# A change to a kernel

A Trainium2 kernel in Tile. Each change is traced through the code before it is run; then its result is given, and at the end why.

## The inputs

From the reference program:

~~~python
D_MODEL = 1024
BATCH = 1
SEQ = 256
DEPTH = 2
ATT_HEAD_DIM = 64
ATT_HEADS = D_MODEL // ATT_HEAD_DIM
ATT_WIDTH = ATT_HEADS * ATT_HEAD_DIM
ROT_DIM = ATT_HEAD_DIM // 4
ROPE_THETA = 500000.0
MOBA_BLOCK = 256
MOBA_TOPK = 3
MOBA_Q_CHUNK = 16
SSM_EXPAND = 2
D_INNER = SSM_EXPAND * D_MODEL
SSM_HEAD_DIM = 64
SSM_HEADS = D_INNER // SSM_HEAD_DIM
SSM_GROUPS = 8
SSM_STATE = 128
SSM_CONV = 4
SSM_CHUNK = 256
XBC_DIM = D_INNER + 2 * SSM_GROUPS * SSM_STATE
D_FF = 4 * D_MODEL
ALPHA = (2 * DEPTH) ** 0.25
BETA = (8 * DEPTH) ** -0.25
LN_EPS = 1e-5
RMS_EPS = 1e-5
IN_SPLITS = (ATT_WIDTH, ATT_WIDTH, ATT_WIDTH, D_INNER, XBC_DIM, SSM_HEADS, D_MODEL, D_MODEL)
IN_WIDTH = sum(IN_SPLITS)
kernel_name = 'moba_ssd_gated_hybrid_deepnorm'
_drawn_inputs = setup_inputs
def setup_inputs(seed: int = 0) -> dict:
    key = jax.random.key(seed)
    ks = jax.random.split(key, 20)
    f32 = jnp.float32
    def nrm(k, shape, scale):
        return jax.random.normal(k, shape, f32) * scale
    x = jax.random.normal(ks[0], (BATCH, SEQ, D_MODEL), f32)
    start = jax.random.randint(ks[1], (BATCH, 1), 0, 1024)
    positions = (start + jnp.arange(SEQ)[None, :]).astype(jnp.int32)
    ln1_g = 1.0 + nrm(ks[2], (DEPTH, D_MODEL), 0.02)
    ln1_b = nrm(ks[3], (DEPTH, D_MODEL), 0.02)
    w_in = nrm(ks[4], (DEPTH, D_MODEL, IN_WIDTH), D_MODEL ** -0.5)
    conv_w = nrm(ks[5], (DEPTH, SSM_CONV, XBC_DIM), SSM_CONV ** -0.5)
    conv_b = nrm(ks[6], (DEPTH, XBC_DIM), 0.01)
    u = jax.random.uniform(ks[7], (DEPTH, SSM_HEADS), f32)
    dt0 = jnp.exp(u * (math.log(0.1) - math.log(0.001)) + math.log(0.001))
    dt_bias = dt0 + jnp.log(-jnp.expm1(-dt0))
    a_log = jnp.log(jax.random.uniform(ks[8], (DEPTH, SSM_HEADS), f32, 1.0, 16.0))
    d_skip = 1.0 + nrm(ks[9], (DEPTH, SSM_HEADS), 0.1)
    ssm_norm_w = 1.0 + nrm(ks[10], (DEPTH, D_INNER), 0.02)
    w_attn_proj = nrm(ks[11], (DEPTH, ATT_WIDTH, D_MODEL), BETA * ATT_WIDTH ** -0.5)
    w_ssm_proj = nrm(ks[12], (DEPTH, D_INNER, D_MODEL), BETA * D_INNER ** -0.5)
    w_out = nrm(ks[13], (DEPTH, D_MODEL, D_MODEL), BETA * D_MODEL ** -0.5)
    ln2_g = 1.0 + nrm(ks[14], (DEPTH, D_MODEL), 0.02)
    ln2_b = nrm(ks[15], (DEPTH, D_MODEL), 0.02)
    w_up = nrm(ks[16], (DEPTH, D_MODEL, D_FF), D_MODEL ** -0.5)
    w_down = nrm(ks[17], (DEPTH, D_FF, D_MODEL), BETA * D_FF ** -0.5)
    return {'x': x, 'positions': positions, 'ln1_g': ln1_g, 'ln1_b': ln1_b, 'w_in': w_in,
            'conv_w': conv_w, 'conv_b': conv_b, 'dt_bias': dt_bias, 'a_log': a_log,
            'd_skip': d_skip, 'ssm_norm_w': ssm_norm_w, 'w_attn_proj': w_attn_proj,
            'w_ssm_proj': w_ssm_proj, 'w_out': w_out, 'ln2_g': ln2_g, 'ln2_b': ln2_b,
            'w_up': w_up, 'w_down': w_down}
def setup_inputs(seed=0):
    import zlib
    import numpy as np
    out = dict(_drawn_inputs(seed))
    spreads = {}
    factors = {'conv_b': 8.0, 'd_skip': 5.714, 'ssm_norm_w': 22.735, 'w_attn_proj': 3.102}
    for name, (base, spread) in spreads.items():
        noise = np.random.default_rng([zlib.crc32(name.encode()), seed]).standard_normal(out[name].shape)
        drawn = base * np.exp(spread * noise) if base else spread * noise
        out[name] = __import__('jax').numpy.asarray(drawn.astype(out[name].dtype))
    for name, factor in factors.items():
        out[name] = (out[name] * factor).astype(out[name].dtype)
    return out
~~~

## The kernel

This version passes the check below. Parts that the changes do not touch are left out, as marked.

~~~python
import math
from collections import defaultdict
from contextlib import ExitStack
import numpy as np
import concourse.bass as bass
import concourse.tile as tile
from concourse import mybir
from concourse._compat import with_exitstack
F32 = mybir.dt.float32
F32R = mybir.dt.float32r
I32 = mybir.dt.int32
AF = mybir.ActivationFunctionType
OP = mybir.AluOpType
D = 1024
S = 256
DEPTH = 2
ALPHA = float(np.float32((2 * DEPTH) ** 0.25))
EPS = 1e-5
NEG = -1.0e30
KD = D // 128
CHUNK = 512
NP = 32 * 5 + 16 + 16
HALVES = 185
HALF = 1024
KF = 32
SLOTS = 370
LATE = 79
U_BUFS = 31
Y_BUFS = 4
LOAD_AHEAD = 8
LOW_AHEAD = 4
START = -10
WARM = 10
SS0, SS_STRIDE = 72, 6.75
SS_AT = tuple(int(SS0 + SS_STRIDE * (2 * g + 1)) + 6 for g in range(8))
AT_S = (98, 111, 118, 125, 132, 138, 145, 152)
AT_V = (111, 125, 132, 138, 145, 152, 159, 165)
def _bcast_rows(ap, offset, n):
    return bass.AP(tensor=ap.tensor, offset=ap.offset + offset, ap=[[0, 128], [1, n]])
def _two_pi_pieces(n, bits):
    rest = 2.0 * math.pi
    out = []
    for _ in range(n):
        if rest == 0.0:
            break
        e = math.floor(math.log2(abs(rest)))
        q = 2.0 ** (e - bits + 1)
        p = round(rest / q) * q
        out.append(p)
        rest -= p
    return out
@with_exitstack
def trunk(ctx: ExitStack, tc: tile.TileContext, x, xT, pos, w, pch, hp, lnp, out):
    nc = tc.nc
    PSUM = bass.MemoryType.PSUM
    consts = ctx.enter_context(tc.tile_pool(name="consts", bufs=1))
    sb = ctx.enter_context(tc.tile_pool(name="sb", bufs=1))
    ps = ctx.enter_context(tc.tile_pool(name="ps", bufs=1, space=PSUM))
    dram = ctx.enter_context(tc.tile_pool(name="dram", bufs=1, space=bass.MemoryType.DRAM))
    ctx.enter_context(tc.manual_schedule())
    slots = {}
# ... lines 62 to 65 left out
    W = {}
    def at(s, fn, *a, **k):
        steps[int(s)].append(lambda: fn(*a, **k))
    busy = set()
    def res(s):
        s = int(s)
        while s in busy:
            s += 1
        busy.add(s)
        return s
    def u_tile(name, dt=F32, shape=(128, 2, CHUNK)):
        return sb.tile(list(shape), dt, name=name, tag="u", bufs=U_BUFS)
    def new_acc(name):
        return ps.tile([128, CHUNK], F32, name=name, tag="acc", bufs=4)
    def new_yav(name):
        return ps.tile([128, CHUNK], F32, name=name, tag="yav", bufs=2)
    def new_tmp(name):
        return ps.tile([128, CHUNK], F32, name=name, tag="tmp", bufs=2)
    raws = {}
    HALVED = ((0, 0), (0, 1), (0, 2))
    def pieces(key, only=None):
        if key not in HALVED:
            return (slice(0, HALF),)
        both = (slice(0, 512), slice(512, HALF))
        return both if only is None else both[only:only + 1]
    def load_half(key, only=None):
        L, h = key
        if key not in raws:
            raws[key] = u_tile(f"raw{L}_{h}", shape=(128, HALF))
        for c in (slice(0, HALF),) if only is None else pieces(key, only):
            nc.sync.dma_start(out=raws[key][:, c], in_=w[L * HALVES + h, :, c])
    def high_half(key, only=None):
        L, h = key
        if key not in W:
            W[key] = u_tile(f"whi{L}_{h}", F32R, (128, HALF))
        for c in pieces(key, only):
            nc.scalar.copy(out=W[key][:, c], in_=raws[key][:, c])
    def low_half(key):
        L, h = key
        lo = u_tile(f"wlo{L}_{h}", F32R, (128, HALF))
        raw = raws.pop(key)
        for c in pieces(key):
            nc.vector.tensor_tensor(out=lo[:, c], in0=raw[:, c], in1=W[key][:, c].bitcast(F32), op=OP.subtract)
        W[key] = (W[key], lo)
    def need(L, h, s, early=None):
        low = s - LOW_AHEAD if early is None else early
        lows[low].append((L, h))
        highs[low - 2].append((L, h))
        loads[low - 2 - LOAD_AHEAD].append((L, h))
    def mm3(o, xh, xl, wh, wl, first, last):
        nc.tensor.matmul(o, xh, wh, start=first, stop=False)
        nc.tensor.matmul(o, xh, wl, start=False, stop=False)
        nc.tensor.matmul(o, xl, wh, start=False, stop=last)
    def cols(base, L, h0, src, alloc, nk=KD, outer_from=None, quiet=False):
        g = {}
        outer_from = nk if outer_from is None else outer_from
        def slot(pairs):
            if "o" not in g:
                g["o"] = alloc()
            for low in range(2):
                for t, k in pairs:
                    wt, c = W[L, h0 + k // 2][low], (k % 2) * CHUNK
                    xh, xl, kk = src(k)
                    for j, x in enumerate((xh, xl)[:2 - low]):
                        nc.tensor.matmul(g["o"][t], x[:, kk, t * 128:t * 128 + 128], wt[:, c:c + CHUNK],
                                         start=(k == 0 and not low and not j), stop=(k == nk - 1 and low == 1))
        s = base
        for k in range(0, outer_from):
            if k % 2 == 0:
                need(L, h0 + k // 2, s)
            slots[s] = (slot, [(0, k), (1, k)])
            s += 1
        for t in range(2):
            for k in range(outer_from, nk, 2):
                if t == 0:
                    need(L, h0 + k // 2, s, base - 12 + k if quiet else None)
                slots[s] = (slot, [(t, k), (t, k + 1)])
                s += 1
        return g
    def acc_pair(name):
        def f():
            f.tile = [new_acc(name + "a"), new_acc(name + "b")]
            return f.tile
        return f
    def yav_pair(name):
        def f():
            f.tile = [new_yav(name + "a"), new_yav(name + "b")]
            return f.tile
        return f
    def rows(base, L, h0, k0, accs, src, outer=False):
        def one(t, n, k):
            wh, wl = W[L, h0 + k - k0]
            xh, xl, kk = src(k)
            mm3(accs()[n, t], xh[:, kk, t * 128:t * 128 + 128], xl[:, kk, t * 128:t * 128 + 128],
                wh[:, n * CHUNK:n * CHUNK + CHUNK], wl[:, n * CHUNK:n * CHUNK + CHUNK], k == 0, k == KF - 1)
        def slot(todo):
            for a in todo:
                one(*a)
# ... lines 164 to 177 left out
    ident = consts.tile([128, 128], F32, name="ident")
# ... lines 179 to 181 left out
    cmask = consts.tile([128, 384], F32, name="cmask")
    amask = consts.tile([128, 256], F32, name="amask")
    mhalf = consts.tile([128, 8], F32, name="mhalf")
    ones = consts.tile([128, 128], F32R, name="ones")
    def late_consts():
        nc.gpsimd.memset(cmask, 1.0)
        nc.gpsimd.memset(amask, 0.0)
        for c in (0, 256):
            nc.gpsimd.affine_select(out=cmask[:, c:c + 128], in_=cmask[:, c:c + 128], pattern=[[1, 128]],
                                    compare_op=OP.is_ge, fill=0.0, base=0, channel_multiplier=-1)
        nc.gpsimd.affine_select(out=amask[:, 128:256], in_=amask[:, 128:256], pattern=[[-1, 128]],
                                compare_op=OP.is_ge, fill=NEG, base=0, channel_multiplier=1)
        nc.gpsimd.memset(mhalf, -0.5)
        nc.vector.tensor_scalar(out=ones, in0=ident, scalar1=0.0, scalar2=1.0, op0=OP.mult, op1=OP.add)
# ... lines 196 to 199 left out
    x_tok = consts.tile([128, 2, D], F32, name="x_tok")
    def new_x(name):
        both = sb.tile([128, KD, 2, S], F32R, name=name, tag="xhl", bufs=1)
        return both[:, :, 0, :], both[:, :, 1, :], both
    X = {}
    X[0] = new_x("x0")
    xraw = {}
    def load_x(j):
        a, n = ((0, 1), (1, 1), (2, 2), (4, 2), (6, 2))[j]
        t = u_tile(f"xraw{j}", shape=(128, n, S))
        nc.sync.dma_start(out=t, in_=xT[:, a:a + n, :])
        xraw[a] = t
    def split_x(k, n):
        src = xraw[k]
        hi, lo = (X[0][i][:, k:k + n, :] for i in range(2))
        nc.scalar.copy(out=hi, in_=src)
        nc.vector.tensor_tensor(out=lo, in0=src, in1=hi.bitcast(F32), op=OP.subtract)
    def load_x_tok():
        nc.sync.dma_start(out=x_tok, in_=x.rearrange("(t p) d -> p t d", p=128))
    cos2 = consts.tile([128, 2, 16], F32, name="cos2")
    sin2 = consts.tile([128, 2, 16], F32, name="sin2")
    R = {}
    def rope_load():
        R["posi"] = consts.tile([128, 2], I32, name="posi")
        nc.gpsimd.dma_start(out=R["posi"], in_=pos)
        R["invf"] = consts.tile([128, 8], F32, name="invf")
        for j in range(8):
            nc.gpsimd.memset(R["invf"][:, j:j + 1], float(np.float32(500000.0 ** (-2.0 * j / 16.0))))
        for n in ("ang", "nrev"):
            R[n] = consts.tile([128, 2, 8], F32, name=n)
    def rope_angles():
        posf = consts.tile([128, 2], F32, name="posf")
        ang, nrev, MAGIC = R["ang"], R["nrev"], 12582912.0
        nc.vector.tensor_copy(posf, R["posi"])
        for t in range(2):
            nc.vector.tensor_scalar(out=ang[:, t, :], in0=R["invf"], scalar1=posf[:, t:t + 1], scalar2=None,
                                    op0=OP.mult)
        nc.vector.tensor_scalar(out=nrev, in0=ang, scalar1=1.0 / (2.0 * math.pi), scalar2=MAGIC,
                                op0=OP.mult, op1=OP.add)
        nc.vector.tensor_scalar(out=nrev, in0=nrev, scalar1=MAGIC, scalar2=None, op0=OP.subtract)
    def rope_reduce(a, b):
        ang, nrev = R["ang"], R["nrev"]
        for p in _two_pi_pieces(8, 6)[a:b]:
            nc.vector.scalar_tensor_tensor(out=ang, in0=nrev, scalar=-p, in1=ang, op0=OP.mult, op1=OP.add)
    def rope_sin():
        ang = R["ang"]
        nc.vector.tensor_scalar(out=ang, in0=ang, scalar1=3.1415925, scalar2=-3.1415925, op0=OP.min, op1=OP.max)
        nc.scalar.activation(sin2[:, :, 8:16], ang, AF.Sin)
    def rope_cos():
        ang, nrev = R["ang"], R["nrev"]
        nc.vector.tensor_scalar(out=sin2[:, :, 0:8], in0=sin2[:, :, 8:16], scalar1=-1.0, scalar2=None, op0=OP.mult)
        nc.vector.scalar_tensor_tensor(out=nrev, in0=ang, scalar=-1.0, in1=ang, op0=OP.mult, op1=OP.min)
        nc.vector.tensor_scalar(out=nrev, in0=nrev, scalar1=math.pi / 2, scalar2=None, op0=OP.add)
        for h in range(2):
            nc.scalar.activation(cos2[:, :, 8 * h:8 * h + 8], nrev, AF.Sin)
    def split_psum(s, hi, lo, src):
        nc.scalar.copy(out=hi, in_=src)
        if s is None:
            nc.vector.tensor_tensor(out=lo, in0=src, in1=hi.bitcast(F32), op=OP.subtract)
            return
        at(s, lambda: nc.vector.tensor_tensor(out=lo, in0=src, in1=hi.bitcast(F32), op=OP.subtract))
    def new_T(name):
        return (u_tile(name + "h", F32R, (128, 4, S)), u_tile(name + "l", F32R, (128, 4, S)))
    def transpose_half(s, dst, src, t, j, name):
        tp = new_tmp(name).rearrange("p (k s) -> p k s", k=4)
        for k in range(4):
            nc.tensor.transpose(tp[:, k, :], src[:, k * 128:k * 128 + 128], ident)
        split_psum(s, dst[0][:, j:j + 4, t * 128:t * 128 + 128], dst[1][:, j:j + 4, t * 128:t * 128 + 128], tp)
    def transpose_pair(src, c, name):
        tp = new_tmp(name).rearrange("p (k s) -> p k s", k=2)
        for k in range(2):
            for t in range(2):
                nc.tensor.transpose(tp[:, k, t * 128:t * 128 + 128],
                                    src[:, t, c + k * 128:c + k * 128 + 128], ident)
        return tp
    def rstd_of(dst, src, n):
        nc.gpsimd.tensor_tensor(out=dst, in0=src, in1=mhalf[:, 0:n], op=OP.pow)
    class Norm:
        def __init__(self, name, mix, gb, xn):
            self.name, self.mix, self.gb, self.xn = name, mix, gb, xn
            self.st, self.mv = {}, {}
        def part(self, t, n, bn=True):
            if n == 0:
                self.st[t] = sb.tile([128, 2, 6], F32, name=f"{self.name}st{t}", tag="st", bufs=3)
                self.mv[t] = sb.tile([128, 5], F32, name=f"{self.name}mv{t}", tag="mv", bufs=3)
            xs = x_tok[:, t, n * CHUNK:n * CHUNK + CHUNK]
            nc.vector.scalar_tensor_tensor(out=xs, in0=xs, scalar=ALPHA, in1=self.mix(n, t),
                                           op0=OP.mult, op1=OP.add)
            if bn:
                self.bn(t, n)
        def bn(self, t, n):
            nc.vector.bn_stats(out=self.st[t][:, n, :], in_=x_tok[:, t, n * CHUNK:n * CHUNK + CHUNK])
        def stats(self, t):
            mv = self.mv[t]
            nc.vector.bn_aggr(out=mv[:, 0:2], in_=self.st[t])
            nc.vector.tensor_scalar(out=mv[:, 2:3], in0=mv[:, 1:2], scalar1=EPS, scalar2=None, op0=OP.add)
            rstd_of(mv[:, 3:4], mv[:, 2:3], 1)
        def scale(self, t, ns=(0, 1)):
            mv, gb = self.mv[t], self.gb()
            for n in ns:
                xs = x_tok[:, t, n * CHUNK:n * CHUNK + CHUNK]
                nc.vector.scalar_tensor_tensor(out=xs, in0=xs, scalar=mv[:, 0:1], in1=gb[n][:, 0, :],
                                               op0=OP.subtract, op1=OP.mult)
                nc.vector.scalar_tensor_tensor(out=xs, in0=xs, scalar=mv[:, 3:4], in1=gb[n][:, 1, :],
                                               op0=OP.mult, op1=OP.add)
        def scale_aside(self, t, n):
            mv, gb = self.mv[t], self.gb()
            xs = x_tok[:, t, n * CHUNK:n * CHUNK + CHUNK]
            nc.vector.scalar_tensor_tensor(out=mv[:, 4:5], in0=mv[:, 0:1], scalar=-1.0, in1=mv[:, 3:4],
                                           op0=OP.mult, op1=OP.mult)
            nc.scalar.activation(xs, xs, AF.Identity, scale=mv[:, 3:4], bias=mv[:, 4:5])
            nc.gpsimd.tensor_tensor(out=xs, in0=xs, in1=gb[n][:, 0, :], op=OP.mult)
            nc.gpsimd.tensor_tensor(out=xs, in0=xs, in1=gb[n][:, 1, :], op=OP.add)
            nc.sync.dma_start(out=out[t * 128:t * 128 + 128, n * CHUNK:n * CHUNK + CHUNK], in_=xs)
        def centre(self, t, n):
            xs = x_tok[:, t, n * CHUNK:n * CHUNK + CHUNK]
            nc.vector.scalar_tensor_tensor(out=xs, in0=xs, scalar=self.mv[t][:, 0:1], in1=self.gb()[n][:, 0, :],
                                           op0=OP.subtract, op1=OP.mult)
        def last(self, t, n, eng):
            xs = x_tok[:, t, n * CHUNK:n * CHUNK + CHUNK]
            nc.vector.scalar_tensor_tensor(out=xs, in0=xs, scalar=self.mv[t][:, 3:4], in1=self.gb()[n][:, 1, :],
                                           op0=OP.mult, op1=OP.add)
            eng.dma_start(out=out[t * 128:t * 128 + 128, n * CHUNK:n * CHUNK + CHUNK], in_=xs)
        def turn(self, t, n):
            transpose_half(None, X[self.xn], x_tok[:, t, n * CHUNK:n * CHUNK + CHUNK], t, 4 * n,
                           f"{self.name}x{t}{n}")
    def load_ln(dst, L, which):
        for n in range(2):
            g = u_tile(f"ln{L}{which}{n}")
            for j in range(2):
                nc.gpsimd.dma_start(out=g[:, j, :], in_=_bcast_rows(
                    lnp, ((L * 2 + which) * 2 + j) * D + n * CHUNK, CHUNK))
            dst.append(g)
    def plan_layer(L):
        B = L * SLOTS
        P = {}
        def load_params():
            P["pc"] = sb.tile([128, NP], F32, name=f"pc{L}", tag="pc", bufs=2)
            nc.gpsimd.dma_start(out=P["pc"], in_=pch[L])
            P["hp"] = sb.tile([128, 2, 32], F32, name=f"hpt{L}", tag="hpt", bufs=2)
            nc.gpsimd.dma_start(out=P["hp"], in_=bass.AP(tensor=hp.tensor, offset=hp.offset + L * 64,
                                                         ap=[[0, 128], [32, 2], [1, 32]]))
        at(B - 40 if L else 1, load_params)
        busy.update(B + v + i for v in AT_S for i in range(2))
        xsrc = lambda k: (X[2 * L][0], X[2 * L][1], k)
        def gemm_ct(o, h, half):
            wh, wl = W[L, h]
            for i in range(4):
                k, c = 4 * half + i, (4 * half + i) * 128
                xh, xl, kk = xsrc(k)
                a, b = wh[:, c:c + 128], wl[:, c:c + 128]
                nc.tensor.matmul(o, a, xh[:, kk, :], start=(k == 0), stop=False)
                nc.tensor.matmul(o, a, xl[:, kk, :], start=False, stop=False)
                nc.tensor.matmul(o, b, xh[:, kk, :], start=False, stop=(k == KD - 1))
        def gemm_ct2(o, h, half, src, k0=None, nh=1):
            wh, wl = W[L, h]
            k0 = 4 * half if k0 is None else k0
            end = k0 + 4 == 8 * nh
            def both():
                for i in range(4):
                    x2, kk = src(k0 + i)
                    nc.tensor.matmul(o, wh[:, (4 * half + i) * 128:(4 * half + i) * 128 + 128],
                                     x2[:, kk].rearrange("p j s -> p (j s)"), start=(k0 + i == 0),
                                     stop=(end and i == 3))
            def left():
                for i in range(4):
                    x2, kk = src(k0 + i)
                    nc.tensor.matmul(o[:, 0:S], wl[:, (4 * half + i) * 128:(4 * half + i) * 128 + 128],
                                     x2[:, kk, 0, :], start=False, stop=False)
            for f in (left, both) if k0 % 8 == 4 else (both, left):
                f()
        def take_right(out, o):
            nc.scalar.copy(out=out, in_=o[:, S:2 * S])
        def add_left(out, o):
            nc.vector.tensor_tensor(out=out, in0=o[:, 0:S], in1=out, op=OP.add)
        def dt_slot(half):
            if half == 0:
                P["dtp"] = new_acc(f"dtp{L}")
            gemm_ct(P["dtp"][:, 0:S], 4, half)
        def dt_evac():
            P["dtc"] = sb.tile([32, S], F32, name=f"dtc{L}", tag="csT", bufs=2)
            nc.scalar.copy(out=P["dtc"], in_=P["dtp"][0:32, 0:S])
        def dt_tok():
            dtp = new_tmp(f"dtt{L}")
            for t in range(2):
                nc.tensor.transpose(dtp[:, t * 32:t * 32 + 32], P["dtc"][:, t * 128:t * 128 + 128],
                                    ident[0:32, 0:32])
            P["dtp"] = dtp
        def dt_softplus():
            hpt, dtp = P["hp"], P["dtp"]
            aneg = sb.tile([128, 32], F32, name=f"aneg{L}", tag="aneg", bufs=1)
            dt = sb.tile([128, 2, 32], F32, name=f"dt{L}", tag="dt", bufs=2)
            dw = sb.tile([128, 4, 64], F32, name=f"dw{L}", tag="dw", bufs=1)
# ... lines 393 to 411 left out
            adt = sb.tile([128, 2, 32], F32, name=f"adt{L}", tag="adt", bufs=1)
            P["adt"] = adt
            nc.vector.tensor_tensor(out=adt, in0=dt, in1=aneg.unsqueeze(1).to_broadcast([128, 2, 32]), op=OP.mult)
        def dt_sums():
            adt = P["adt"]
            csp = new_tmp(f"csp{L}")
            nc.tensor.matmul(csp[0:32, 0:256], adt[:, 0, :], cmask[:, 0:256], start=True, stop=False)
            nc.tensor.matmul(csp[0:32, 128:256], adt[:, 1, :], cmask[:, 0:128], start=False, stop=True)
            csT = sb.tile([32, S], F32, name=f"csT{L}", tag="csT", bufs=2)
            nc.scalar.copy(out=csT, in_=csp[0:32, 0:256])
            P["csT"] = csT
            P["csd"] = dram.tile([32, S], F32, name=f"csd{L}", tag="csd", bufs=2)
            nc.sync.dma_start(out=P["csd"], in_=csT)
        def dt_turn():
            ctp = new_tmp(f"ctp{L}")
            for t in range(2):
                nc.tensor.transpose(ctp[:, t * 32:t * 32 + 32], P["csT"][:, t * 128:t * 128 + 128],
                                    ident[0:32, 0:32])
            cst = sb.tile([128, 2, 32], F32, name=f"cst{L}", tag="cst", bufs=2)
            nc.vector.tensor_copy(cst.rearrange("p t h -> p (t h)"), ctp[:, 0:64])
            P["cst"] = cst
        need(L, 4, B + 8)
        for half in range(2):
            slots[B + 8 + half] = (dt_slot, half)
        at(B + 10, dt_evac)
        at(B + 12, dt_tok)
        at(B + 12, dt_softplus)
        at(B + 17, dt_sums)
        at(B + 27, dt_turn)
        busy.update(B + i for i in (12, 17, 27))
        XB = B + 10
        cacc, c4s = {}, {}
        def conv_slot(i, half):
            if half == 0:
                cacc[i] = new_acc(f"acc_x{L}_{i}")
            gemm_ct(cacc[i][:, 0:S], 5 + i, half)
        def conv_taps(i, first):
            if i % 4 == 0 and first:
                c4s[i // 4] = u_tile(f"cv{L}_{i // 4}", shape=(128, 4, S))
            pc, c, o = P["pc"], c4s[i // 4][:, i % 4, :], cacc[i][:, 0:S]
            q = i * 5
            if first:
                nc.scalar.activation(c, o, AF.Identity, scale=pc[:, q + 3:q + 4], bias=pc[:, q + 4:q + 5])
                return
            for j in range(3):
                d = 3 - j
                nc.vector.scalar_tensor_tensor(out=c[:, d:S], in0=o[:, 0:S - d], scalar=pc[:, q + j:q + j + 1],
                                               in1=c[:, d:S], op0=OP.mult, op1=OP.add)
        def conv_silu(b):
            nc.scalar.activation(c4s[b], c4s[b], AF.Silu)
        xs_t, cbm = {}, {}
        def xs_turn(b, t):
            if t == 0:
                xs_t[b] = u_tile(f"xs{L}{b}")
            tp = new_tmp(f"xtp{L}{b}{t}")
            for i in range(4):
                nc.tensor.transpose(tp[:, i * 128:i * 128 + 128], c4s[b][:, i, t * 128:t * 128 + 128], ident)
            nc.scalar.copy(out=xs_t[b][:, t, :], in_=tp)
        def xs_dt(b, t):
            x = xs_t[b][:, t, :].rearrange("p (h d) -> p h d", h=8)
            nc.gpsimd.tensor_tensor(out=x, in0=x, in1=P["dt"][:, t, 8 * b:8 * b + 8].unsqueeze(2).to_broadcast(
                [128, 8, 64]), op=OP.mult)
        def cb_make(g):
            c4 = c4s[4 + g // 2]
            bt, ct = c4[:, 2 * (g % 2), :], c4[:, 2 * (g % 2) + 1, :]
            cp = new_tmp(f"cbp{L}{g}")
            nc.tensor.matmul(cp[:, 0:256], bt[:, 0:128], ct, start=True, stop=True)
            nc.tensor.matmul(cp[:, 256:384], bt[:, 128:256], ct[:, 128:256], start=True, stop=True)
            cbm[g] = sb.tile([128, 384], F32, name=f"cb{L}{g}", tag="cb", bufs=8)
            nc.vector.tensor_tensor(out=cbm[g], in0=cp[:, 0:384], in1=cmask, op=OP.mult)
        for i in range(32):
            need(L, 5 + i, XB + 2 * i)
            for half in range(2):
                slots[XB + 2 * i + half] = (conv_slot, i, half)
            at(XB + 2 * i + 2, conv_taps, i, True)
            at(XB + 2 * i + 3, conv_taps, i, False)
        for b in range(8):
            r = XB + 8 * b + 8
            at(r + 2, conv_silu, b)
            for j in range(2):
                if b < 4:
                    e = res(r + 7 + j)
                    at(e, xs_turn, b, j)
                    at(e, xs_dt, b, j)
                else:
                    at(res(r + 5 + j), cb_make, 2 * (b - 4) + j)
        T = {}
        def qk_evac(which, c, f):
            tk = T[which + "s", c] = u_tile(f"{which}s{L}{c}")
            for t in range(2):
                nc.scalar.copy(out=tk[:, t, :], in_=f.tile[t])
        def qk_rope(which, c):
            tk = T[which + "s", c]
            rt = sb.tile([128, 2, 8, 16], F32, name=f"{which}r{L}{c}", tag="rope", bufs=1)
            t4 = tk.rearrange("p t (h d) -> p t h d", h=8)
            for o in range(2):
                nc.vector.tensor_tensor(
                    out=rt[:, :, :, 8 * o:8 * o + 8], in0=t4[:, :, :, 8 - 8 * o:16 - 8 * o],
                    in1=sin2[:, :, 8 * o:8 * o + 8].unsqueeze(2).to_broadcast([128, 2, 8, 8]), op=OP.mult)
            a = t4[:, :, :, 0:16]
            nc.vector.tensor_tensor(out=a, in0=a, in1=cos2.unsqueeze(2).to_broadcast([128, 2, 8, 16]), op=OP.mult)
            nc.vector.tensor_tensor(out=a, in0=a, in1=rt, op=OP.add)
        def qk_turn(which, c, j):
            if j == 0:
                T[which, c] = u_tile(f"{which}T{L}{c}", shape=(128, 4, S))
            tp = transpose_pair(T[which + "s", c], 256 * j, f"{which}tp{L}{c}{j}")
            eng = nc.scalar.copy if j == 0 else nc.vector.tensor_copy
            eng(out=T[which, c][:, 2 * j:2 * j + 2, :], in_=tp)
        def v_evac(c, f):
            T["v", c] = u_tile(f"v{L}{c}")
            for t in range(2):
                nc.scalar.copy(out=T["v", c][:, t, :], in_=f.tile[t])
        for c in range(2):
            for i, which in enumerate("qkv"):
# ... lines 526 to 528 left out
                cols(base, L, 37 + 4 * (j - 1) if j else 0, xsrc, f,
                     outer_from=0 if (j == 0 and L) else None, quiet=True)
                if which == "v":
                    at(base + 8, v_evac, c, f)
                else:
                    late = LATE if (j == 0 and not L) else 0
                    at(base + 9, qk_evac, which, c, f)
                    at(base + 9 + late, qk_rope, which, c)
                    at(res(base + 12 + late), qk_turn, which, c, 0)
                    at(res(base + 13 + late), qk_turn, which, c, 1)
        zs, ga, gs = {}, {}, {}
        zb = {}
        def z_slot(i, half):
            if half == 0:
                zb[i] = new_acc(f"acc_z{L}_{i}")
            gemm_ct2(zb[i], 57 + i, half, lambda k: (X[2 * L][2], k))
        def z_right(i):
            if i % 4 == 0:
                zs[i // 4] = u_tile(f"z{L}{i // 4}", shape=(128, 4, S))
            take_right(zs[i // 4][:, i % 4, :], zb[i])
        def z_left(i):
            add_left(zs[i // 4][:, i % 4, :], zb.pop(i))
        def z_silu(b):
            nc.scalar.activation(zs[b], zs[b], AF.Silu)
        for i in range(16):
            base = B + 114 + 2 * i
            need(L, 57 + i, base)
            for half in range(2):
                slots[base + half] = (z_slot, i, half)
            at(base + 2, z_right, i)
            at(base + 3, z_left, i)
            if i % 4 == 3:
                at(base + 4, z_silu, i // 4)
        def gate_evac(d, n, f, name):
            d[n] = u_tile(f"{name}{L}{n}")
            for t in range(2):
                nc.scalar.activation(d[n][:, t, :], f.tile[t], AF.Sigmoid)
        for d, name, base, h0 in ((ga, "ga", B + 146, 73), (gs, "gs", B + 162, 81)):
            for n in range(2):
                f = acc_pair(f"acc_{name}{L}{n}")
                cols(base + 8 * n, L, h0 + 4 * n, xsrc, f)
                at(base + 8 * n + 8, gate_evac, d, n, f, name)
        G = {}
        attT = {}
        def at_scores(p):
            sp = [new_tmp(f"sp{L}_{2 * p + i}") for i in range(2)]
            c, kk = p // 4, p % 4
            for a, b in ((0, 128), (128, 384)):
                for i in range(2):
                    qh, kh = T["q", c][64 * i:64 * i + 64, kk, :], T["k", c][64 * i:64 * i + 64, kk, :]
                    nc.tensor.matmul(sp[i][:, a:b], qh[:, a:a + 128], kh[:, 0:b - a], start=True, stop=True)
            for i in range(2):
                at_mask(2 * p + i, sp[i])
        def at_mask(h, sp):
            e = sb.tile([128, 384], F32, name=f"pe{L}_{h}", tag="e15", bufs=4)
            nm = sb.tile([128, 6], F32, name=f"nm{L}_{h}", tag="nm", bufs=3)
            for t, (a, b) in enumerate(((0, 128), (128, 384))):
                nc.vector.tensor_tensor_reduce(out=e[:, a:b], in0=sp[:, a:b], in1=amask[:, 256 + a - b:256], scale=-0.125,
                                               scalar=3.0e38, op0=OP.add, op1=OP.min, accum_out=nm[:, t:t + 1])
            G["e", h], G["nm", h] = e, nm
        def at_exp(h):
            e, nm = G["e", h], G["nm", h]
            for t, (a, b) in enumerate(((0, 128), (128, 384))):
                nc.scalar.activation(e[:, a:b], e[:, a:b], AF.Exp, scale=-1.0, bias=nm[:, t:t + 1],
                                     accum_out=nm[:, 2 + t:3 + t])
        def at_norm(h):
            e, nm = G["e", h], G.pop(("nm", h))
            nc.vector.reciprocal(out=nm[:, 4:6], in_=nm[:, 2:4])
            for t, (a, b) in enumerate(((0, 128), (128, 384))):
                nc.vector.tensor_scalar(out=e[:, a:b], in0=e[:, a:b], scalar1=nm[:, 4 + t:5 + t], scalar2=None,
                                        op0=OP.mult)
        def at_turn(h):
            e = G.pop(("e", h))
            tp = new_tmp(f"pt{L}_{h}")
            for i in range(3):
                nc.tensor.transpose(tp[:, i * 128:i * 128 + 128], e[:, i * 128:i * 128 + 128], ident)
            pt = sb.tile([128, 384], F32, name=f"pts{L}_{h}", tag="pt", bufs=2)
            nc.scalar.copy(out=pt, in_=tp[:, 0:384])
            G["pt", h] = pt
# ... lines 608 to 620 left out
        def at_out(s, g):
            if g % 2 == 0:
                attT[g // 2] = new_T(f"attT{L}{g // 2}")
            r = slice(2 * (g % 2), 2 * (g % 2) + 2)
            split_psum(s, attT[g // 2][0][:, r, :], attT[g // 2][1][:, r, :], G.pop(("av", g)))
        def at_pair(p):
            s = B + AT_S[p]
            at(s, at_scores, p)
            for i in range(2):
                at(s + 1 + i, at_exp, 2 * p + i)
                at(s + 2 + i, at_norm, 2 * p + i)
            v = B + AT_V[p]
            r = v - 5
            for i in range(2):
                r = res(r)
                at(r, at_turn, 2 * p + i)
                r += 1
            assert r < v
            at(v, at_av, p)
            if p % 2 == 1:
                at(v + 1, at_out, v + 1, p // 2)
        E = {}
        yT = {}
        def ss_load(p):
            E["pb", p] = sb.tile([128, 2, S], F32, name=f"pb{L}_{p}", tag="pb", bufs=2)
            nc.sync.dma_start(out=E["pb", p].rearrange("p i s -> p (i s)"),
                              in_=P["csd"][2 * p:2 * p + 2, :].rearrange("h s -> (h s)").partition_broadcast(128))
        def ss_seg(p):
            pb = E.pop(("pb", p))
            e = sb.tile([128, 2, 384], F32, name=f"ev{L}_{p}", tag="e3", bufs=3)
            cst = P["cst"]
            for i in range(2):
                h = 2 * p + i
                for t in range(2):
                    nc.vector.tensor_scalar(out=e[:, i, 256 * t:256 + 128 * t], in0=pb[:, i, 128 * t:256],
                                            scalar1=cst[:, t, h:h + 1], scalar2=0.0,
                                            op0=OP.subtract, op1=OP.min)
            E[p] = e
        def ss_exp(p):
            nc.scalar.activation(E[p], E[p], AF.Exp)
        def ss_mask(p):
            e = E[p]
            nc.vector.tensor_tensor(out=e, in0=e, in1=cbm[p // 2].unsqueeze(1).to_broadcast([128, 2, 384]),
                                    op=OP.mult)
        def ss_y(p):
            g = p // 2
            if p % 2 == 0:
                E["yp", g] = new_yav(f"yp{L}{g}").rearrange("p (k s) -> p k s", k=2)
            yp, e, xt = E["yp", g][:, p % 2, :], E.pop(p), xs_t[p // 4]
            for t in range(2):
                for i in range(2):
                    hs = slice((2 * (p % 4) + i) * 64, (2 * (p % 4) + i) * 64 + 64)
                    nc.tensor.matmul(yp[64 * i:64 * i + 64, 128 * t:256], xt[:, t, hs],
                                     e[:, i, 256 * t:256 + 128 * t], start=(t == 0), stop=(t == 1))
        def ss_sum(g):
            y = sb.tile([128, 2, S], F32, name=f"y{L}{g}", tag="y", bufs=Y_BUFS)
            yp = E.pop(("yp", g))
            for k in range(2):
                ct = 2 * g + k
                nc.vector.scalar_tensor_tensor(out=y[:, k, :], in0=c4s[ct // 4][:, ct % 4, :],
                                               scalar=P["pc"][:, 176 + ct:177 + ct], in1=yp[:, k, :],
                                               op0=OP.mult, op1=OP.add)
            E["y", g] = y
        def ss_gate(g):
            y = E["y", g]
            k = 2 * (g % 2)
            nc.vector.tensor_tensor(out=y, in0=y, in1=zs[g // 2][:, k:k + 2, :], op=OP.mult)
        def ss_square(g):
            E["sq", g] = sb.tile([128, 2, S], F32, name=f"sq{L}{g}", tag="sq", bufs=1)
            nc.scalar.activation(E["sq", g], E["y", g], AF.Square)
        def ss_add(g):
            sq = E["sq", g]
            nc.vector.tensor_tensor(out=sq[:, 0, :], in0=sq[:, 0, :], in1=sq[:, 1, :], op=OP.add)
        def ss_sq_high(g):
            E["sh", g] = sb.tile([128, 2, S], F32R, name=f"sh{L}{g}", tag="sh", bufs=1)
            nc.scalar.copy(out=E["sh", g][:, 0, :], in_=E["sq", g][:, 0, :])
        def ss_sq_low(g):
            sh = E["sh", g]
            nc.vector.tensor_tensor(out=sh[:, 1, :], in0=E.pop(("sq", g))[:, 0, :], in1=sh[:, 0, :].bitcast(F32),
                                    op=OP.subtract)
        def ss_mean(g):
            tp = new_tmp(f"sqp{L}{g}")
            sh = E.pop(("sh", g))
            for j in range(2):
                nc.tensor.matmul(tp[:, 0:S], ones, sh[:, j, :], start=(j == 0), stop=(j == 1))
            r = sb.tile([128, S], F32, name=f"rs{L}{g}", tag="rs", bufs=1)
            rc = sb.tile([128, 8], F32, name=f"rc{L}{g}", tag="rc", bufs=2)
            nc.vector.transpose(r, tp[:, 0:S])
            nc.vector.tensor_scalar(out=rc, in0=r.rearrange("p (b r) -> p b r", b=8)[:, :, 0],
                                    scalar1=1.0 / 256.0, scalar2=EPS, op0=OP.mult, op1=OP.add)
            rstd_of(rc, rc, 8)
            E["rs", g], E["rc", g] = r, rc
        def ss_rstd(g):
            nc.vector.transpose(E["rs", g].rearrange("p (b r) -> p b r", b=8),
                                E.pop(("rc", g)).unsqueeze(2).to_broadcast([128, 8, 32]))
        def ss_scale(g):
            y, r = E["y", g], E.pop(("rs", g))
            for k in range(2):
                ct = 2 * g + k
                nc.vector.scalar_tensor_tensor(out=y[:, k, :], in0=y[:, k, :],
                                               scalar=P["pc"][:, 160 + ct:161 + ct], in1=r,
                                               op0=OP.mult, op1=OP.mult)
        def ss_high(g):
            if g % 2 == 0:
                yT[g // 2] = new_T(f"yT{L}{g // 2}")
            k = 2 * (g % 2)
            nc.scalar.copy(out=yT[g // 2][0][:, k:k + 2, :], in_=E["y", g])
        def ss_low(g):
            k = 2 * (g % 2)
            hi, lo = (a[:, k:k + 2, :] for a in yT[g // 2])
            nc.vector.tensor_tensor(out=lo, in0=E.pop(("y", g)), in1=hi.bitcast(F32), op=OP.subtract)
        free = 0
        for g in range(8):
            v = B + SS_AT[g]
            for p in (2 * g, 2 * g + 1):
                s = int(B + SS0 + SS_STRIDE * p)
                at(s - 10, ss_load, p)
                at(s - 1, ss_seg, p)
                at(s + 2, ss_exp, p)
                at(s + 3, ss_mask, p)
                at(v, ss_y, p)
            at(v + 1, ss_sum, g)
            s = free = max(v + 2, B + 114 + 8 * (g // 2) + 12, free + 7)
            for i, step in ((-1, ss_gate), (1, ss_square), (2, ss_add), (3, ss_sq_high), (5, ss_sq_low)):
                at(s + i, step, g)
            s = res(s + 8)
            at(s, ss_mean, g)
            at(s + 2, ss_rstd, g)
            at(s + 2, ss_scale, g)
            at(s + 3, ss_high, g)
            at(s + 5, ss_low, g)
        for p in range(8):
            at_pair(p)
        mT, mb = {}, {}
        gb1, gb2 = [], []
        def ap_gate(n, f):
            for t in range(2):
                a = ga[n][:, t, :]
                nc.vector.tensor_tensor(out=a, in0=f.tile[t], in1=a, op=OP.mult)
        def merge(n, t, f):
            m = gs[n][:, t, :]
            nc.vector.tensor_tensor(out=m, in0=f.tile[t], in1=m, op=OP.mult)
            nc.vector.tensor_tensor(out=m, in0=m, in1=ga[n][:, t, :], op=OP.add)
        def merge_turn(n, t):
            if t == 0:
                mT[n] = new_T(f"mT{L}{n}")
            transpose_half(None, mT[n], gs[n][:, t, :], t, 0, f"mTt{L}{n}{t}")
        for n in range(2):
            f = acc_pair(f"acc_ap{L}{n}")
            cols(B + 178 + 8 * n, L, 89 + 4 * n, lambda k: (*attT[k // 4], k % 4), f)
            at(B + 178 + 8 * n + 8, ap_gate, n, f)
        for n in range(2):
# ... lines 773 to 788 left out
        def new_x_at(i):
            X[i] = new_x(f"x{i}")
# ... lines 791 to 803 left out
        M = B + 242
        hT, hr = {}, {}
        msrc = lambda k: (X[2 * L + 1][0], X[2 * L + 1][1], k)
        def up_relu(c, t, o):
            if t == 0:
                hr[c] = u_tile(f"rl{L}{c}")
            nc.scalar.activation(hr[c][:, t, :], o, AF.Relu)
        def up_square(c, t):
            r = hr[c][:, t, :]
            nc.vector.tensor_tensor(out=r, in0=r, in1=r, op=OP.mult)
        def up_turn(s, t):
            if t == 0:
                hT[0] = new_T(f"hT{L}0")
            transpose_half(s, hT[0], hr[0][:, t, :], t, 0, f"hTt{L}{t}")
# ... lines 818 to 823 left out
        ub = {}
        def up_slot(c, i, half):
            if half == 0:
                ub[c, i] = (new_tmp if i % 2 else new_yav)(f"up{L}{c}{i}")
            gemm_ct2(ub[c, i], 125 + 8 * (c - 1) + i, half, lambda k: (X[2 * L + 1][2], k))
        def up_part(c, i):
            return hr[c][:, i // 2, (i % 2) * S:(i % 2) * S + S]
        def up_right(c, i):
            if i == 0:
                hr[c] = u_tile(f"rl{L}{c}")
            take_right(up_part(c, i), ub[c, i])
        def up_left(c, i):
            add_left(up_part(c, i), ub.pop((c, i)))
        def up_relu_square(c, j):
            r = hr[c][:, j, :]
            nc.vector.scalar_tensor_tensor(out=r, in0=r, scalar=0.0, in1=r, op0=OP.max, op1=OP.mult)
        def up_high(c, j):
            if j == 0:
                hT[c] = new_T(f"hT{L}{c}")
            nc.scalar.copy(out=hT[c][0][:, 2 * j:2 * j + 2, :], in_=hr[c][:, j, :].rearrange("p (k s) -> p k s", k=2))
        def up_low(c, j):
            nc.vector.tensor_tensor(out=hT[c][1][:, 2 * j:2 * j + 2, :],
                                    in0=hr[c][:, j, :].rearrange("p (k s) -> p k s", k=2),
                                    in1=hT[c][0][:, 2 * j:2 * j + 2, :].bitcast(F32), op=OP.subtract)
# ... lines 848 to 862 left out
        def dacc():
            if not D2:
                for n in range(2):
                    for t in range(2):
                        D2[n, t] = new_acc(f"acc_d{L}{n}{t}")
            return D2
# ... lines 869 to 880 left out
        if last:
# ... lines 882 to 889 left out
            for n in range(2):
                at(e + 4, nm2.last, 1, n, (nc.sync, nc.scalar)[n])
            return
        at(e, nm2.scale, 0)
        at(e + 2, nm2.part, 1, 0, False)
        at(e + 3, nm2.turn, 0, 0)
        at(e + 3, nm2.bn, 1, 0)
        at(e + 4, nm2.part, 1, 1)
        at(e + 4, nm2.turn, 0, 1)
        at(e + 4, nm2.stats, 1)
        at(e + 4, nm2.scale, 1)
        at(e + 7, nm2.turn, 1, 0)
        at(e + 8, nm2.turn, 1, 1)
        busy.update(e + i for i in (3, 4, 7, 8))
    at(3, late_consts)
    at(2, rope_load)
    at(74, rope_angles)
    at(76, rope_reduce, 0, 4)
    at(77, rope_reduce, 4, 8)
    at(78, rope_sin)
    at(79, rope_cos)
    at(150, load_x_tok)
    for L in range(DEPTH):
        plan_layer(L)
    def pull(d, first):
        for s in sorted(s for s in d if s < first):
            d[first] += d.pop(s)
        d[first].sort()
    for d, first in ((loads, START + 1), (highs, -3), (lows, -3)):
        pull(d, first)
# ... lines 920 to 942 left out
        for key in highs.get(s, ()):
            high_half(key)
        for key in lows.get(s, ()):
# ... lines 946 to 948 left out
        for key in loads.get(s, ()):
# ... lines 950 to 953 left out
def _cols(m, c0, n):
    kb = m.shape[0] // 256
    a = m[:, c0:c0 + n * CHUNK].reshape(kb, 2, 128, n, CHUNK)
    return a.transpose(3, 0, 2, 1, 4).reshape(n * kb, 128, HALF)
def _rows(m):
    return m.reshape(-1, 128, D)
def _tiles(m, starts):
    out = [m[:, a:a + 128].reshape(-1, KD, 128, 128).transpose(0, 2, 1, 3).reshape(-1, 128, HALF) for a in starts]
    return np.concatenate(out)
def _layout(inputs):
    f = {k: np.asarray(v) for k, v in inputs.items()}
    halves, pch, hp, lnp = [], [], [], []
    X = 5120
# ... lines 967 to 969 left out
    for L in range(DEPTH):
# ... lines 971 to 1005 left out
def kernel(**inputs):
# ... lines 1007 to 1010 left out
    for name, a in _layout(inputs).items():
        a = np.ascontiguousarray(a)
        arrays[f"in_{name}_dram"] = a
        args.append(nc.dram_tensor(f"in_{name}_dram", a.shape, mybir.dt.from_np(a.dtype), kind="ExternalInput").ap())
    args.append(nc.dram_tensor("out_0_dram", (S, D), F32, kind="ExternalOutput").ap())
# ... lines 1016 to 1020 left out
~~~

## The check

Each version is built for the chip and then run in the instruction-level simulator with its race detector on. The run must end, and the outputs must be finite and agree with the reference within bounds. A version can fail by a data race, a semaphore race, a deadlock, NaN or inf, wrong values, a read of memory that it has not written, or a refusal by the build. The simulator fills memory that was never written with NaN and refuses most reads of bytes that still belong to an earlier tile. Tile gives a tile its slot at its first write; tiles of one tag take their slots in the order in which the code first writes them, while other ready work may be reordered; a deadlock over slots is found when the kernel is built. The race detector takes semaphore waits and drains, with what follows from them, as order. Queue order serves between TensorE's matmuls and transposes, except in the row-tile case below; on another engine it does not order a compute instruction's write after an earlier compute instruction's read, whatever the distance. It also counts as data races, when nothing orders them, two engines on one PSUM bank and 32-partition quadrant, reads included; two matmuls from different row tiles of one tiling mode into one bank and quadrant; and two Pool instructions in which different Q7 cores both read or both write the same 16 partitions, the cores being counted from each operand's start partition. A wait on an engine's compute instruction covers its earlier compute instructions. Most reads of SBUF or PSUM bytes last written under another tensor's name are refused, padding included.

## Change 1, to the kernel above

~~~diff
--- before.py
+++ after.py
@@ -33,6 +33,7 @@
 WARM = 10
 SS0, SS_STRIDE = 72, 6.75
 SS_AT = tuple(int(SS0 + SS_STRIDE * (2 * g + 1)) + 6 for g in range(8))
+GATES = 180
 AT_S = (98, 111, 118, 125, 132, 138, 145, 152)
 AT_V = (111, 125, 132, 138, 145, 152, 159, 165)
 def _bcast_rows(ap, offset, n):
@@ -88,6 +89,8 @@
             return (slice(0, HALF),)
         both = (slice(0, 512), slice(512, HALF))
         return both if only is None else both[only:only + 1]
+    def aside(h):
+        return (5 <= h < 37 or 57 <= h < 73) and h % 2
     def load_half(key, only=None):
         L, h = key
         if key not in raws:
@@ -105,7 +108,8 @@
         lo = u_tile(f"wlo{L}_{h}", F32R, (128, HALF))
         raw = raws.pop(key)
         for c in pieces(key):
-            nc.vector.tensor_tensor(out=lo[:, c], in0=raw[:, c], in1=W[key][:, c].bitcast(F32), op=OP.subtract)
+            eng = nc.gpsimd if aside(h) else nc.vector
+            eng.tensor_tensor(out=lo[:, c], in0=raw[:, c], in1=W[key][:, c].bitcast(F32), op=OP.subtract)
         W[key] = (W[key], lo)
     def need(L, h, s, early=None):
         low = s - LOW_AHEAD if early is None else early
@@ -370,8 +374,8 @@
                 f()
         def take_right(out, o):
             nc.scalar.copy(out=out, in_=o[:, S:2 * S])
-        def add_left(out, o):
-            nc.vector.tensor_tensor(out=out, in0=o[:, 0:S], in1=out, op=OP.add)
+        def add_left(out, o, to=None):
+            nc.vector.tensor_tensor(out=out if to is None else to, in0=o[:, 0:S], in1=out, op=OP.add)
         def dt_slot(half):
             if half == 0:
                 P["dtp"] = new_acc(f"dtp{L}")
@@ -434,17 +438,24 @@
         for half in range(2):
             slots[B + 8 + half] = (dt_slot, half)
         at(B + 10, dt_evac)
-        at(B + 12, dt_tok)
-        at(B + 12, dt_softplus)
-        at(B + 17, dt_sums)
-        at(B + 27, dt_turn)
-        busy.update(B + i for i in (12, 17, 27))
+        at(B + 13, dt_tok)
+        at(B + 13, dt_softplus)
+        at(B + 21, dt_sums)
+        at(B + 36, dt_turn)
+        busy.update(B + i for i in (13, 21, 36))
         XB = B + 10
         cacc, c4s = {}, {}
         def conv_slot(i, half):
             if half == 0:
-                cacc[i] = new_acc(f"acc_x{L}_{i}")
-            gemm_ct(cacc[i][:, 0:S], 5 + i, half)
+                cacc[i] = (new_yav if i % 3 == 2 else new_acc)(f"acc_x{L}_{i}")
+            gemm_ct2(cacc[i], 5 + i, half, lambda k: (X[2 * L][2], k))
+        rights = {}
+        def conv_right(i):
+            if i % 2 == 0:
+                rights[i // 2] = sb.tile([128, 2, S], F32, name=f"xr{L}_{i // 2}", tag="y", bufs=Y_BUFS)
+            take_right(rights[i // 2][:, i % 2, :], cacc[i])
+        def conv_left(i):
+            add_left(rights[i // 2][:, i % 2, :], cacc[i], cacc[i][:, 0:S])
         def conv_taps(i, first):
             if i % 4 == 0 and first:
                 c4s[i // 4] = u_tile(f"cv{L}_{i // 4}", shape=(128, 4, S))
@@ -483,18 +494,20 @@
             need(L, 5 + i, XB + 2 * i)
             for half in range(2):
                 slots[XB + 2 * i + half] = (conv_slot, i, half)
-            at(XB + 2 * i + 2, conv_taps, i, True)
-            at(XB + 2 * i + 3, conv_taps, i, False)
+            at(XB + 2 * i + 2, conv_right, i)
+            at(XB + 2 * i + 2, conv_left, i)
+            at(XB + 2 * i + 4, conv_taps, i, True)
+            at(XB + 2 * i + 5, conv_taps, i, False)
         for b in range(8):
             r = XB + 8 * b + 8
-            at(r + 2, conv_silu, b)
+            at(r + 5, conv_silu, b)
             for j in range(2):
                 if b < 4:
-                    e = res(r + 7 + j)
+                    e = res(r + 12 + j)
                     at(e, xs_turn, b, j)
                     at(e, xs_dt, b, j)
                 else:
-                    at(res(r + 5 + j), cb_make, 2 * (b - 4) + j)
+                    at(res(r + 12 + j), cb_make, 2 * (b - 4) + j)
         T = {}
         def qk_evac(which, c, f):
             tk = T[which + "s", c] = u_tile(f"{which}s{L}{c}")
@@ -548,8 +561,8 @@
             take_right(zs[i // 4][:, i % 4, :], zb[i])
         def z_left(i):
             add_left(zs[i // 4][:, i % 4, :], zb.pop(i))
-        def z_silu(b):
-            nc.scalar.activation(zs[b], zs[b], AF.Silu)
+        def z_silu(b, r=slice(0, 4)):
+            nc.scalar.activation(zs[b][:, r, :], zs[b][:, r, :], AF.Silu)
         for i in range(16):
             base = B + 114 + 2 * i
             need(L, 57 + i, base)
@@ -557,17 +570,22 @@
                 slots[base + half] = (z_slot, i, half)
             at(base + 2, z_right, i)
             at(base + 3, z_left, i)
-            if i % 4 == 3:
+            if i in (1, 3):
+                at(base + 4, z_silu, 0, slice(i - 1, i + 1))
+            elif i % 4 == 3:
                 at(base + 4, z_silu, i // 4)
         def gate_evac(d, n, f, name):
             d[n] = u_tile(f"{name}{L}{n}")
             for t in range(2):
-                nc.scalar.activation(d[n][:, t, :], f.tile[t], AF.Sigmoid)
+                nc.scalar.copy(out=d[n][:, t, :], in_=f.tile[t])
+        def gate_sigmoid(d, n):
+            nc.scalar.activation(d[n], d[n], AF.Sigmoid)
         for d, name, base, h0 in ((ga, "ga", B + 146, 73), (gs, "gs", B + 162, 81)):
             for n in range(2):
                 f = acc_pair(f"acc_{name}{L}{n}")
                 cols(base + 8 * n, L, h0 + 4 * n, xsrc, f)
                 at(base + 8 * n + 8, gate_evac, d, n, f, name)
+                at(B + GATES + n, gate_sigmoid, d, n)
         G = {}
         attT = {}
         def at_scores(p):
@@ -634,7 +652,7 @@
             for i in range(2):
                 r = res(r)
                 at(r, at_turn, 2 * p + i)
-                r += 1
+                r += 1 + p // 7
             assert r < v
             at(v, at_av, p)
             if p % 2 == 1:
@@ -740,15 +758,15 @@
                 at(s + 3, ss_mask, p)
                 at(v, ss_y, p)
             at(v + 1, ss_sum, g)
-            s = free = max(v + 2, B + 114 + 8 * (g // 2) + 12, free + 7)
+            s = free = max(v + 2, B + 114 + (4 * g + 8 if g < 2 else 8 * (g // 2) + 12), free + 7)
             for i, step in ((-1, ss_gate), (1, ss_square), (2, ss_add), (3, ss_sq_high), (5, ss_sq_low)):
                 at(s + i, step, g)
-            s = res(s + 8)
+            s = res(s + 9)
             at(s, ss_mean, g)
-            at(s + 2, ss_rstd, g)
-            at(s + 2, ss_scale, g)
-            at(s + 3, ss_high, g)
-            at(s + 5, ss_low, g)
+            at(s + 3, ss_rstd, g)
+            at(s + 3, ss_scale, g)
+            at(s + 4, ss_high, g)
+            at(s + 6, ss_low, g)
         for p in range(8):
             at_pair(p)
         mT, mb = {}, {}
@@ -903,11 +921,11 @@
         busy.update(e + i for i in (3, 4, 7, 8))
     at(3, late_consts)
     at(2, rope_load)
-    at(74, rope_angles)
-    at(76, rope_reduce, 0, 4)
-    at(77, rope_reduce, 4, 8)
-    at(78, rope_sin)
-    at(79, rope_cos)
+    at(7, rope_angles)
+    at(8, rope_reduce, 0, 4)
+    at(9, rope_reduce, 4, 8)
+    at(10, rope_sin)
+    at(11, rope_cos)
     at(150, load_x_tok)
     for L in range(DEPTH):
         plan_layer(L)
~~~

### Trace

1. Hunks in order.
- `GATES = 180`: a step number.
- `aside(h)`, `low_half`: odd halves 5–36 and 57–72 do their subtraction on Pool; tag "u".
- `add_left`: optional target.
- dt steps move 12/17/27 to 13/21/36; `busy` follows.
- `conv_slot`: `gemm_ct2` over all 512 columns, every third tile in tag "yav". New `conv_right`, `conv_left`, `rights` (tag "y", 4 slots).
- Taps +2, silu +3, `xs_turn` r+12, `cb_make` r+12.
- `z_silu` split for block 0.
- Gates copied out, sigmoid at 180/181.
- `at_turn` spacing `1 + p // 7`.
- ss: earlier `s` for g<2, mean at `res(s + 9)`, followers +1.
- Rope angles to steps 7–11.

2. Pool subtraction. Operands are `lo` (F32R), `raw` and `W[key]`, all SBUF, all [128, 1024] from partition 0. Pool touches no PSUM here, and each core keeps its own 16 partitions, so cores do not overlap. Halves 0–2, the split ones, are not aside. The Trainium skill does not state how Pool rounds to F32R; the residual is small either way.

3. Conv sums. Half 0 (k0=0) runs `both` with `start=(k0 + i == 0)` over 512 columns, then `left` without start into 0:256. Half 1 (k0=4) runs `left`, then `both`, with stop at i=3, since `end` is 4+4==8. Left holds wh·xh + wl·xh, right holds wh·xl. Only the first matmul clears the bank's bits, so one group owns the bank. The sum equals the old three products.

4. Does `conv_left` break a PSUM rule? `out=cacc[i][:,0:S]`, `in0` is the same PSUM region and `in1` is `rights` in SBUF: one PSUM input and a 4-byte write, which the Trainium skill allows VectorE. It reads what ACT's `take_right` wrote, so the two engines are ordered on that bank. `conv_taps` at XB+2i+4 reads the result on ACT, then at +5 on DVE after ACT wrote `c`. Tile's bank dependencies cover each hand-over.

5. Conv PSUM slots. yav: i=2, 5, 8; tile 8 starts at XB+16 and tile 2's last tap is XB+9. acc: 0, 1, 3, 4, 6; tile 6 starts at XB+12 and tile 0 ends at XB+5. Last: i=29 (yav) taps end at B+73, i=31 (acc) at B+77; `ss_y(0)` starts at B+84. The qkv bases are partly left out, but 74 for the second projection finds i=27, 28 finished at 69 and 71.

6. Tag "y". `rights[0]` is written at B+12, and the last `conv_left` is at B+74. The first `ss_sum` allocates at B+85. Later, y4 at 139 needs `ss_low(0)` at 131+6=137; y5 at 153 needs 146; y6 at 166 needs 153; y7 at 180 needs 160. All in order.

7. Consumers of conv. Block b's last tap is XB+8b+11, silu XB+8b+13. `xs_turn(0)` is at B+30, after `dt` at 13; the last x block is at B+54, before `ss_y` at 84. `cb_make` for g=0 is at 62, with `ss_mask(0)` at 75; g=7 is at 87, needed after 160. `dt_turn` at 36 precedes `ss_seg(0)` at 71 and `csd` precedes `ss_load` at 62.

8. z and gates. `ss_gate(0)` at 121 needs zs[0][:,0:2], silu at 114+2+4=120; `ss_gate(1)` at 128 needs 124; `ss_gate(2)` at 135 needs 132; `ss_gate(4)` at 149 needs 140. `gs[1]` is copied at 178, sigmoid at 181, and `ap_gate(0)` comes at 186. Order closes these.

9. The assert `r < v` for p=7. `busy` holds the AT_S pairs. Means: g0 131; g1 138→140; g2 145→147; g3 152→154; g4 159; g5 166. Turns: p3 134,135; p4 141,142; p5 148,149; p6 155,156; p7 160, then res(162)=162, r=164 < 165. It holds, and norm at 154/155 is earlier.

10. Tags with one slot in ss. sq: allocated s+1, freed s+5, spacing at least 7. rs: allocated at mean, freed 3 later. sh: allocated at s+3, freed by `ss_mean`. g1 has s=129, so mean is at 140; g2 has s=136, so `ss_sq_high(2)` writes sh at 139. The write of the next sh tile is now coded one step before the last read of the previous one. The same holds for g2/g3 (146 against 147) and g3/g4 (153 against 154). Formerly mean sat at s+8, before s+10.

11. Is that a deadlock? ACT's write at 139 must wait for PE's two matmuls of `ss_mean(1)` at 140. What does PE need to reach them? `sh` low from DVE at 134; a "tmp" slot, with the two `at_scores(5)` tiles of 138 read by DVE's `at_mask` at 138; z weights for slots 138 and 139, whose high was made at 132 and low, on Pool, at 134; acc slot for z i=12, freed by `z_left(8)` at 133. None is an ACT instruction at or after 139. So no cycle appears on engine queues, and the wait is short. For 146/147 the matmuls need scores at 145 masked on DVE; 153/154 likewise at 152. What remains is whether the slot allocator accepts a first write coded ahead of the release; other ready work may go first, and PE's matmuls are ready, so the release can be reached.

12. Tag "u", 31 slots. At 178: c4s[3], xs[3], attT 4, zs[3], yT 8 (yT[3] now from 177), ga 2, gs 2, making 19. Weights, in the printed order highs, lows, loads: 5 raw, 4 high, 3 low = 12. The sum is 31, which fits. At 179 xs[3] leaves and at 180 c4s[3] and zs[3] leave. Around 83, about 11 plus 12 is well below.

13. Rope. `rope_load` at 2 precedes 7; `sin2`/`cos2` at 10–11 precede `qk_rope` at 88. dt: `csT` has two slots for two tiles. Pool queue: `xs_dt` at 30 waits for a turn at 30, while lows queued after it serve slots from 34 on; no cycle.

14. Weighing. No unordered pair, unwritten read or changed sum was found. The riskiest new access is `ss_sq_high` into the one-slot "sh" tag ahead of `ss_mean`; it is closed by PE's matmuls depending only on other engines' work before step 139. If anything breaks, it would be a deadlock there. The forecast is a pass.

Verdict before the run: it passes the check (chance of passing: 63 in 100).

### Result

The version passed the check.

## Why change 1 passed

A near version deadlocked:

~~~text
DeadlockException: Deadlock detected!
Tile y04_2575 (needed by I-2576, InstTensorScalarPtr from kernel.py::696) is waiting for a slot of tag 'y' of pool 'sb' (bufs=4); all of that tag's slots are held by y00_1549, y01_1775, y02_1994, y03_2268.
Tile sqp01_2646 (needed by I-2647, InstMatmult from kernel.py::721) is waiting for a slot of tag 'tmp' of pool 'ps' (bufs=2); all of that tag's slots are held by pt0_8_2597, pt0_9_2624.
If the tiles on a line above must be live at the same time, raise bufs= for their tag or give some of them another tag.
  line 1032, in kernel: with tile.TileContext(nc) as tc:
~~~

From that version to this one:

~~~diff
--- before.py
+++ after.py
@@ -562,6 +562,6 @@
         def z_left(i):
             add_left(zs[i // 4][:, i % 4, :], zb.pop(i))
-        def z_silu(b):
-            nc.scalar.activation(zs[b], zs[b], AF.Silu)
+        def z_silu(b, r=slice(0, 4)):
+            nc.scalar.activation(zs[b][:, r, :], zs[b][:, r, :], AF.Silu)
         for i in range(16):
             base = B + 114 + 2 * i
@@ -571,5 +571,7 @@
             at(base + 2, z_right, i)
             at(base + 3, z_left, i)
-            if i % 4 == 3:
+            if i in (1, 3):
+                at(base + 4, z_silu, 0, slice(i - 1, i + 1))
+            elif i % 4 == 3:
                 at(base + 4, z_silu, i // 4)
         def gate_evac(d, n, f, name):
@@ -757,5 +759,5 @@
                 at(v, ss_y, p)
             at(v + 1, ss_sum, g)
-            s = free = max(v + 2, B + 114 + 8 * (g // 2) + 12, free + 7)
+            s = free = max(v + 2, B + 114 + (4 * g + 8 if g < 2 else 8 * (g // 2) + 12), free + 7)
             for i, step in ((-1, ss_gate), (1, ss_square), (2, ss_add), (3, ss_sq_high), (5, ss_sq_low)):
                 at(s + i, step, g)
~~~

The deciding place is tag "y", whose four slots hold the y tiles of the groups. The fifth, made by `ss_sum(4)`, needs the slot of y0, whose last read is `ss_low(0)`. Both run on VectorE, so `ss_low(0)` must be queued first.

`ss_sum(4)` sits at v+1 = 138+1 = 139. With `4 * g + 8 if g < 2`, group 0 has s = max(86, 122, 7) = 122. The mean goes to `res(131)` = 131 and `ss_low(0)` to 137, two steps earlier. `ss_gate(0)` at 121 is fed by the split `z_silu`, which for i = 1 runs at 120.

The near version has s = 126, so the mean is at 135 and `ss_low(0)` at 141, after 139. That is its message: `y04_2575` waits while `y00_1549` to `y03_2268` hold the tag. The blocked write is thus ahead of the read that would free y0. The second line of the message (`sqp01_2646` waiting on `pt0_8_2597` and `pt0_9_2624`) is likely a consequence.

The deciding rule comes from the code and the message: where the last read of a tile and the write that needs its slot run on one engine, the read must be queued first. The deadlock is found at build, so no program results.

On a chip. No chip run of this version is shown, and a pass in the simulator leaves that open.

The trace in hindsight. The forecast was right. Step 6 decided it: "y4 at 139 needs `ss_low(0)` at 131+6=137"; its other pairs also recount (153 against 146, 166 against 153, 180 against 160).

Step 12 is false in "yT[3] now from 177": group 6 has s = 167, its mean is at 176 and `ss_high(6)` at 180. So yT holds 6 tiles at 178, the listed tiles number 17, and with its 12 weight tiles the sum is 29, not 31.

Step 14 ranks "sh" as riskiest; the near run shows "y" was the narrow place. The pass settles the doubt left open in step 11 about the one-slot "sh" tag, and the PSUM order in step 4 for the simulator. Steps 5 and 12 rest partly on left-out lines.

To carry over. When a change moves the last read of a tile in a tag with few slots, compare its step with the step of the write that needs that slot on the same engine, and check that the inputs of the earlier chain (here the SiLU of z) are ready by then.
